# A change to a kernel

A Trainium2 kernel in raw Bass. Each change is traced through the code before it is run; then its result is given, and at the end why.

## The inputs

From the reference program:

~~~python
D_MODEL = 1024
BATCH = 1
SEQ = 256
DEPTH = 2
DEC_BATCH = 8
DEC_SEQ = 1
PAST_LEN = 2048
PAGE_SIZE = 128
N_AB_LAYERS = (DEPTH + 1) // 2
N_C_LAYERS = DEPTH // 2
CHUNK = 64
GLA_HEADS = 4
GLA_DK = D_MODEL // 2 // GLA_HEADS
GLA_DV = D_MODEL // GLA_HEADS
GLA_KEY = GLA_HEADS * GLA_DK
GLA_VAL = GLA_HEADS * GLA_DV
GLA_RANK = 16
GLA_NORMALIZER = 16.0
SSD_INNER = D_MODEL
SSD_HEADDIM = 64
SSD_HEADS = SSD_INNER // SSD_HEADDIM
SSD_STATE = 128
SSD_GROUPS = 2
SSD_CONV = 4
SSD_CONV_DIM = SSD_INNER + 2 * SSD_GROUPS * SSD_STATE
HG_EXPAND = 128
HG_HEADS = D_MODEL // HG_EXPAND
HG_F = HG_HEADS * HG_EXPAND
HG_I = D_MODEL
HG_DI = HG_I // HG_HEADS
N_EXPERTS = 16
N_GROUPS = 4
EXPERTS_PER_GROUP = N_EXPERTS // N_GROUPS
TOP_K = 2
D_FF_EXPERT = 512
ALPHA = (2 * DEPTH) ** 0.25
BETA = (8 * DEPTH) ** -0.25
EPS = 1e-5
AB_SPLITS = (GLA_KEY, GLA_KEY, GLA_VAL, GLA_VAL, GLA_RANK, SSD_INNER, SSD_CONV_DIM, SSD_HEADS)
AB_IN = sum(AB_SPLITS)
C_IN = sum(C_SPLITS)
~~~

The reference program's inputs, by name, type and shape:

~~~text
x_prompt: float32 [1, 256, 1024]
x_sample: float32 [8, 1, 1024]
state_gla: float32 [1, 8, 4, 128, 256]
state_ssd: float32 [1, 8, 16, 128, 64]
state_conv: float32 [1, 8, 3, 1536]
state_hgrn: float32 [1, 8, 8, 128, 128]
w_in_ab: float32 [1, 1024, 5664]
w_gk2: float32 [1, 16, 512]
b_gk2: float32 [1, 512]
gla_norm_w: float32 [1, 256]
conv_w: float32 [1, 4, 1536]
conv_b: float32 [1, 1536]
dt_bias: float32 [1, 16]
a_log: float32 [1, 16]
d_skip: float32 [1, 16]
ssd_norm_w: float32 [1, 1024]
w_out_ab: float32 [1, 2048, 1024]
w_in_c: float32 [1, 1024, 4096]
lower_bounds: float32 [2, 1024]
hg_norm_w: float32 [1, 128]
w_out_c: float32 [1, 1024, 1024]
router_w: float32 [1024, 16]
router_bias: float32 [16]
w_gate: float32 [2, 16, 1024, 512]
w_up: float32 [2, 16, 1024, 512]
w_down: float32 [2, 16, 512, 1024]
ln1_w: float32 [2, 1024]
ln1_b: float32 [2, 1024]
ln2_w: float32 [2, 1024]
ln2_b: float32 [2, 1024]
~~~

## The kernel

This version passes the check below. Parts that the changes do not touch are left out, as marked.

~~~python
from contextlib import ExitStack
import concourse.bass as bass
from concourse import mybir
F32 = mybir.dt.float32
ALU = mybir.AluOpType
ACT = mybir.ActivationFunctionType
AX = mybir.AxisListType.X
P = 128
D = 1024
DC = D // P
NP = 256
NB = 8
T = NP + NB
DEPTH = 2
ALPHA = (2 * DEPTH) ** 0.25
EPS = 1e-5
C = 64
NC = NP // C
# ... lines 19 to 29 left out
NORM_GLA, NORM_SSD, NORM_HG = 256, 512, 128
# ... lines 31 to 42 left out
Q0, K0, VV0, G0, Z0, XS0, B0, C0 = 0, 4, 8, 16, 24, 32, 40, 42
# ... lines 44 to 51 left out
AB_AHEAD, AB_GLA, AB_SSD = 6, 8, 32
HEAD_FEED = (4, 4, 4, 5, 4, 4, 4, 4, 4, 4, 4, 3)
HEAD_POINTS = (sum(HEAD_FEED[:4]), sum(HEAD_FEED[:7]), sum(HEAD_FEED))
AB_POINTS = [AB_GLA] + [(DC * AB_GLA + HEAD_POINTS[2] * h + at) // DC for h in range(4) for at in HEAD_POINTS]
# ... lines 56 to 63 left out
def trunk_program(nc, ins, outs):
# ... lines 65 to 67 left out
    with ExitStack() as ctx:
        def sb(name, shape, dt=F32):
            return ctx.enter_context(nc.sbuf_tensor(name, shape, dt))
        sems = {}
        def sem(name):
            if name not in sems:
                sems[name] = ctx.enter_context(nc.semaphore(name))
            return sems[name]
        bank = [ctx.enter_context(nc.psum_tensor(f"bank{i}", [P, 512], F32)) for i in range(8)]
        ring = sb("ring", [P, SLOTS, SLOT_W])
        xT = sb("xT", [P, DC, T])
        A = sb("A", [P, AB_CHUNKS, T])
        W = sb("W", [P, 10880])
        ident = sb("ident", [P, P])
        ones = sb("ones", [P, P])
# ... lines 83 to 102 left out
        eps_col = sb("eps_col", [P, 1])
        def area(base, *shape):
            n = 1
            for s in shape:
                n *= s
            assert base + n <= W.shape[1]
            v = W[:, base:base + n]
            if len(shape) == 2:
                v = v.rearrange("p (a b) -> p a b", a=shape[0])
            if len(shape) == 3:
                v = v.rearrange("p (a b c) -> p a b c", a=shape[0], b=shape[1])
            return v
# ... lines 115 to 123 left out
        AB_IN0, GLA_ST0, SSD_ST0, AB_OUT0, MOE0 = 0, 11, 13, 15, 19
# ... lines 125 to 139 left out
        C_IN0 = MOE0 + MOE_SLOTS
# ... lines 141 to 143 left out
        MOE1 = C_OUT0 + 2
        def c_in(g):
            return (C_IN0 if g < 4 else C_IN4 - 4) + g
        PLACE = [0, 1, 0, 1, 0, 1, 0, 1, 0, 1, 0, 2, 3, 4, 5, 2, 3, 1, 0]
# ... lines 148 to 154 stand in the diff
        NTH_HALF = [sum(IN_MOE[m] and PLACE[m] == PLACE[n] for m in range(n + 1)) for n in range(len(PLACE))]
        FILLED = ("first_filled", "slot_filled")
# ... lines 157 to 169 left out
        class Steps:
            def __init__(self, eng, name):
                self.eng, self.sem, self.n = eng, sem(name), 0
            def add(self, ins):
                ins.then_inc(self.sem, 1)
                self.n += 1
            def settle(self):
                self.eng.wait_ge(self.sem, self.n)
            def run(self, ins):
                self.add(ins)
                self.settle()
# ... lines 181 to 208 left out
        def _(sp):
# ... lines 210 to 231 left out
            def fill(n, src):
                if n in EXTRA_FREE:
                    name, value = EXTRA_FREE[n]
                    sp.wait_ge(sem(name), value)
                elif BEFORE[n] >= 0:
                    name, value = last_reader(BEFORE[n])
                    sp.wait_ge(sem(name), value)
                sp.dma_start(place_of(n), src).then_inc(sem(f"slot_filled{PLACE[n]}"), 16)
# ... lines 240 to 303 left out
        gkg = sb("gkg", [P, 4, T])
# ... lines 305 to 326 left out
        def head_area(h):
            b = 3072 * (h % 2)
            names = {}
            for i, n in enumerate(["G", "E1", "E2", "EL", "EG", "QD"]):
                names[n] = area(b + 256 * i, NP)
            names["ktm"] = area(b + 1536, NC, P)
            names["vtm"] = area(b + 2048, NC, 256)
            names["vdec"] = area(b + 1536, 256)[DR:DR + NB, :]
            names["kmask"] = area(b + 2048, NB, P)[DR:DR + NB, :, :]
            names["vdec_rows"] = area(b + 1536, 256)[DR:P, :]
            names["kmask_rows"] = area(b + 2048, NB, P)[DR:P, :, :]
# ... lines 338 to 344 stand in the diff
            n0, heads = (HG_ST0, 8) if layer else (GLA_ST0, 4)
# ... lines 346 to 353 stand in the diff
        def c_bank(m):
            return bank[1 + 6 * (m % 2)]
        def dec_update(b, dv):
            at = b * dv % 512
            return bank[6][:, at:at + dv]
# ... lines 359 to 362 left out
        def read_turned(layer, J):
            return bank[4][:, 256:256 + J * NB] if layer else bank[2][:, 400:400 + J * NB]
# ... lines 365 to 391 left out
        def _(pool):
# ... lines 393 to 426 left out
            def clear_rows():
                for h in range(2):
                    hb = head_area(h)
# ... lines 430 to 434 left out
            def store_prompt_state(layer, h, dv, dst_p):
                pool.wait_ge(sem("heads_states_ready"), 4 * layer + h + 1)
                pool.dma_start(dst_p[0, 0, h], ST[:, h % 2, NC - 1, 0:dv]).then_inc(
# ... lines 438 to 441 left out
            def gate_head_gla(h):
# ... lines 443 to 447 left out
                st.settle()
                for j in range(2):
# ... lines 450 to 456 stand in the diff
                st.settle()
                pool.sem_inc(sem("heads_gated"), 1)
            def gate_head_hg(h):
# ... lines 460 to 466 stand in the diff
            def gate_z(first, end):
                for c in range(Z0 + first, Z0 + end):
# ... lines 469 to 536 left out
                if h in (2, 4, 6):
                    gate_head_hg(h // 2 - 1)
# ... lines 539 to 545 stand in the diff
            stage_end(pool, 6)
            expert_start(1)
# ... lines 548 to 552 left out
        def _(pe):
# ... lines 554 to 589 left out
            def gated_heads(layer, nh, dv, qa, ka, va, v_ready, between, fill):
                H0, J = 4 * layer, dv // P
                per = 512 // dv
                F = NB // per
                F0 = 16 * layer
                def turn_v(h):
                    n = H0 + h
# ... lines 597 to 599 left out
                    for c in range(NC):
                        for j in range(J):
                            tr = pe.transpose(bank[c // per][0:C, (c % per) * dv + j * P:(c % per) * dv + (j + 1) * P],
# ... lines 603 to 610 stand in the diff
                    tr.then_inc(sem("heads_rows_turned"), 1)
                def scores(h):
                    hb, n = head_area(h), H0 + h
                    pe.wait_ge(sem("heads_prepared"), n + 1)
# ... lines 615 to 621 stand in the diff
                    mm.then_inc(sem("heads_scores_ready"), 1)
                    for c in range(NC):
                        s = slice(c * C, (c + 1) * C)
                        tr = pe.transpose(bank[3][0:C, c * P:(c + 1) * P], hb["EL"][:, s], ident[:, :])
                    tr.then_inc(sem("heads_k_turned"), 1)
                def update(h):
                    hb = head_area(h)
                    pe.wait_ge(sem("heads_kv_copied"), 3 * (H0 + h) + 3)
                    for c in range(NC):
                        mm = pe.matmul(bank[c // per][:, (c % per) * dv:(c % per + 1) * dv], hb["ktm"][0:C, c, :],
                                       hb["vtm"][0:C, c, 0:dv], start=True, stop=True)
                    mm.then_inc(sem("heads_updates_ready"), 1)
                def decode(h, q):
                    hb, n = head_area(h), H0 + h
                    if q == 0:
                        pe.wait_ge(sem("heads_kmask_ready"), n + 1)
                    for i in quarters(layer, q):
                        if i >= 1:
                            pe.wait_ge(sem("heads_dec_updated"), F0 + F * h + i)
                        for b in range(per * i, per * (i + 1)):
                            mm = pe.matmul(dec_update(b, dv), hb["kmask_rows"][:, b, :], hb["vdec_rows"][:, 0:dv],
                                           start=True, stop=True)
                        mm.then_inc(sem("heads_dec_update_ready"), 1)
                def outputs(h):
                    hb, n = head_area(h), H0 + h
# ... lines 647 to 662 stand in the diff
                        pe.wait_ge(sem("heads_kv_copied"), 3 * n + 6)
                    for i in range(NB // 4):
                        for q in range(4):
                            b = 4 * i + q
                            mm = pe.matmul(bank[3][32 * q:32 * q + 32, i * dv:(i + 1) * dv],
# ... lines 668 to 687 stand in the diff
                turn_rows(0)
                between()
                scores(0)
                update(0)
                for h in range(nh):
                    decode(h, 0)
                    fill(h, 0)
                    if h + 1 < nh:
                        turn_v(h + 1)
                    fill(h, 1)
# ... lines 698 to 704 stand in the diff
                    fill(h, 4)
                    decode(h, 2)
                    fill(h, 5)
                    if h + 1 < nh:
                        turn_rows(h + 1)
                    fill(h, 6)
                    decode(h, 3)
                    fill(h, 7)
                    outputs(h)
                    fill(h, 9)
# ... lines 715 to 723 stand in the diff
                for c in range(NCS):
                    s = slice(c * CS, (c + 1) * CS)
                    pe.transpose(t[:, 16 * c:16 * c + 16], dtT[:, 1, s], ident[0:16, 0:16])
                    pe.transpose(t[:, 32 + 16 * c:48 + 16 * c], dtT[:, 0, s], ident[0:16, 0:16])
                pe.transpose(t[0:NB, 64:80], dtT[:, 0, NP:T], ident[0:16, 0:16])
                for c in range(NCS):
                    pe.matmul(t[:, 80 + 16 * c:96 + 16 * c],
                              dtT[:, 1, (c + 1) * CS - 1:(c + 1) * CS].to_broadcast([16, P]), ident[0:16, 0:16],
                              start=True, stop=True)
                for b in range(NB):
                    mm = pe.matmul(t[:, 112 + 16 * b:128 + 16 * b],
                                   dtT[:, 2, NP + b:NP + b + 1].to_broadcast([16, P]), ident[0:16, 0:16],
# ... lines 736 to 744 left out
            for g in range(2):
# ... lines 746 to 770 left out
                def square_sums(of):
                    pe.wait_ge(sem("ssd_squared"), of + 1)
# ... lines 773 to 843 left out
            def out_part(m, part):
                slot_ready(pe, AB_OUT0 + m // 2)
                w = slot(AB_OUT0 + m // 2, 16)
                for c in part:
                    src = A[:, (VV0 + c) if c < 8 else (XS0 + c - 8), :]
                    if c >= 8:
                        pe.wait_ge(sem("ssd_finished"), c - 7)
                    mm = pe.matmul(out_bank(m)[:, 0:T], w[:, c, (m % 2) * P:(m % 2 + 1) * P], src,
                                   start=(c == 0), stop=(c == 15))
# ... lines 853 to 859 stand in the diff
            out_part(2, gla_half)
# ... lines 861 to 898 left out
            def experts(n0, layer):
# ... lines 900 to 906 left out
                def turn_tokens(i):
                    b, c0 = i // 2, 4 * (i % 2)
                    for c in range(c0, c0 + 4):
                        tr = pe.transpose(bank[4 + i][:, (c % 4) * P:(c % 4 + 1) * P],
                                          xT[:, c, b * P:(b + 1) * P], ident[:, :])
                    tr.then_inc(sem("xtm_turned"), 1)
# ... lines 913 to 961 left out
                def turn_hidden(p):
                    pe.wait_ge(sem("moe_hidden"), p + 2)
                    for f in range(4):
                        tr = pe.transpose(bank[0][:, f * P:(f + 1) * P], hid[:, f * P:(f + 1) * P], ident[:, :])
                    tr.then_inc(sem("moe_turned"), 1)
# ... lines 967 to 989 left out
                def turn_weights(q0):
                    for q in range(q0, q0 + 4):
# ... lines 992 to 996 left out
                        pe.transpose(bank[4 + q % 4][:, NP:T], WS2[0:NB, 2 * q:2 * q + 2, :].rearrange("p e s -> p (e s)"),
                                     ident[0:NB, 0:NB]).then_inc(sem("pt_turned"), 1)
# ... lines 999 to 1025 left out
                with pe.If(flag > 0):
                    pe.wait_ge(sem("over_gates"), 3 * layer + 1)
                    for b in range(2):
                        tr = pe.transpose(bank[7][0:16, b * P:(b + 1) * P], rt[:, 6, b, :], ident[:, :])
                    tr.then_inc(sem("over_gates"), 1)
# ... lines 1031 to 1102 left out
                project_c(m)
            gated_heads(1, 8, 128, lambda h: A[:, h, :], lambda h: A[:, 32 + h, :], lambda h, j: A[:, VAL0 + h, :],
# ... lines 1105 to 1111 stand in the diff
            experts(MOE1, 1)
            norm_squares(3)
            pe.sem_inc(sem("stage_ended"), 1)
        @block.scalar
        def _(act):
# ... lines 1117 to 1124 left out
            def exps(layer, h):
                hb, n = head_area(h), 4 * layer + h
# ... lines 1127 to 1131 left out
                act.activation(hb["E1"], hb["E1"], ACT.Exp).then_inc(sem("heads_exps"), 1)
                act.wait_ge(sem("heads_exps"), n + 1)
            def small_exp():
                act.wait_ge(sem("small_loaded"), 48)
                act.activation(small[:, 2:3], small[:, 1:2], ACT.Exp).then_inc(sem("a_exp"), 1)
            def bound_tanh():
                act.wait_ge(sem("lb_steps"), 2)
                act.activation(lbc[:, 0, :], lbc[:, 2, :], ACT.Tanh, scale=0.5).then_inc(sem("lb_steps"), 1)
            def gate_logs(out, z, n):
# ... lines 1141 to 1143 left out
                act.activation(out, out, ACT.Ln, bias=1.0).then_inc(sem("gates_ln"), 1)
            def dt_exp():
                act.wait_ge(sem("dt_steps"), 1)
                act.activation(dtT[:, 2, :], dtT[:, 1, :], ACT.Exp).then_inc(sem("dt_steps"), 1)
            def take_ab(m):
                c = AB_ORDER[m]
                act.wait_ge(sem("in0_ready"), m + 1)
                if c in GATED:
                    i = GATED.index(c)
                    if i >= 12:
                        act.wait_ge(sem("z_gated"), i - 11)
                    elif i >= 8:
                        act.wait_ge(sem("heads_gated"), (i - 8) // 2 + 1)
                    act.activation(gate_tanh(c), ab_bank(m)[:, 0:T], ACT.Tanh, scale=0.5).then_inc(sem("in0_tanh"), 1)
                act.copy(A[:, c, :], ab_bank(m)[:, 0:T]).then_inc(sem("in0_copied"), 1)
            def conv_tanh(point):
                for c in CONV_FILLS[point]:
                    i = CONV.index(c)
                    act.wait_ge(sem("conv_done"), i + 1)
                    act.activation(A[:, c, :], conv_acc(c), ACT.Tanh).then_inc(sem("conv_tanh"), 1)
            def fill_ab(h, i):
                for m in range(AB_POINTS[3 * h + i], AB_POINTS[3 * h + i + 1]):
# ... lines 1166 to 1171 stand in the diff
            take_ab(1)
            gate_logs(dtT[:, 1, :], dtT[:, 0, :], 1)
            take_ab(2)
            dt_exp()
            take_ab(3)
            exps(0, 0)
# ... lines 1178 to 1184 stand in the diff
                    hb = head_area(h)
                    act.wait_ge(sem("heads_v_turned"), (H0 + h) + 1)
                    for i in range(NC // per):
                        act.copy(hb["vtm"][0:C, per * i:per * (i + 1), 0:dv],
                                 bank[i][0:C, :].rearrange("p (c v) -> p c v", v=dv)).then_inc(sem("heads_kv_copied"), 1)
                    if per == NC:
                        act.sem_inc(sem("heads_kv_copied"), 1)
                def copy_k(h):
                    hb = head_area(h)
                    act.wait_ge(sem("heads_k_turned"), (H0 + h) + 1)
# ... lines 1195 to 1205 stand in the diff
                copy_v(0)
                between()
                copy_k(0)
                for h in range(nh):
# ... lines 1210 to 1231 stand in the diff
                st.add(act.copy(s_tm[:, :, :], t[:, 0:64].rearrange("p (a h) -> p a h", h=16)))
                st.add(act.copy(s_dd[0:NB, :], t[0:NB, 64:80]))
                st.add(act.copy(s_el[:, :, :], t[:, 80:112].rearrange("p (a h) -> p a h", h=16)))
                st.add(act.copy(s_egd[:, :, :], t[:, 112:240].rearrange("p (a h) -> p a h", h=16)))
                st.settle()
# ... lines 1237 to 1243 stand in the diff
            st.add(act.activation(s_w[:, :, :], s_w[:, :, :], ACT.Exp))
            st.add(act.activation(s_el[:, :, :], s_el[:, :, :], ACT.Exp))
            st.settle()
            act.sem_inc(sem("w_steps"), 1)
            for g in range(2):
                act.wait_ge(sem("ssd_turned"), g + 1)
                st.add(act.copy(s_bdec[0:NB, :], bank[7][0:NB, 0:P]))
                st.add(act.copy(s_btm[:, :, :], bank[4][:, 256:512].rearrange("p (c k) -> p c k", k=P)))
                st.settle()
                act.sem_inc(sem("ssd_btm_copied"), 1)
                m0 = AB_SSD + 6 * g
# ... lines 1255 to 1262 stand in the diff
                        e = s_E[:, c, 2 * pr:2 * pr + 2, :]
                        st.add(act.activation(e, e, ACT.Exp))
                    if pr in (0, 2):
                        take_ab(m0 + 1 + pr // 2)
                st.settle()
                act.sem_inc(sem("ssd_exps"), 1)
                take_ab(m0 + 3)
                take_ab(m0 + 4)
                act.wait_ge(sem("ssd_update_ready"), 2 * g + 1)
                st.run(act.copy(s_S[:, 0, :], bank[7][:, :]))
                act.sem_inc(sem("ssd_state0"), 1)
                act.wait_ge(sem("eg_steps"), 2 * g + 1)
                st.run(act.copy(s_eg[:, :], bank[5][:, :]))
                act.sem_inc(sem("eg_steps"), 1)
                for i in range(2):
                    act.wait_ge(sem("ssd_reads_ready"), 2 * g + i + 1)
                    act.copy(s_read[:, i, :], bank[5 + 2 * i][:, :]).then_inc(sem("ssd_reads_copied"), 1)
# ... lines 1280 to 1282 left out
                st.run(act.activation(s_sq[:, :, :], A[:, XS0 + 4 * g:XS0 + 4 * g + 4, :], ACT.Square,
                                      scale=NORM_SSD ** -0.5))
# ... lines 1285 to 1290 left out
            def norm_part(k, bcol, after):
                act.preload_act_table_set("natural_log_exp_and_others")
                for c in range(DC):
                    act.wait_ge(sem("norm_centered"), DC * k + c + 1)
                    act.activation(lnsq[:, c, :], xT[:, c, :], ACT.Square, scale=D ** -0.5).then_inc(
# ... lines 1296 to 1298 left out
                act.activation(lnr[:, :], lnr[:, :], ACT.Exp, scale=-0.5).then_inc(sem("norm_roots"), 1)
# ... lines 1300 to 1306 left out
            def experts(layer):
                E0 = E_N * layer
                act.wait_ge(sem("moe_logits"), 3 * layer + 1)
                act.copy(logits4, bank[2][:, 0:T]).then_inc(sem("moe_logits"), 1)
# ... lines 1311 to 1316 left out
                for i in range(4):
                    act.wait_ge(sem("xtm_turned"), 4 * layer + i + 1)
                    act.copy(xtm[:, i // 2, (i % 2) * 512:(i % 2 + 1) * 512], bank[4 + i][:, :]).then_inc(
# ... lines 1320 to 1327 left out
                def turned(p):
                    act.wait_ge(sem("moe_turned"), p + 1)
                    act.copy(hT, bank[0][:, :]).then_inc(sem("hT_copied"), 1)
                def copies(pair, p):
# ... lines 1332 to 1335 left out
                    act.copy(Y[:, 0:512], bank[4][:, :]).then_inc(sem("y_copied0"), 1)
                def weights_turned(q0):
                    for q in range(q0, q0 + 4):
                        act.wait_ge(sem("pt_turned"), 8 * layer + q + 1)
                        act.copy(PT[:, q, :], bank[4 + q % 4][:, 0:T]).then_inc(sem("pt_copied"), 1)
# ... lines 1341 to 1352 left out
                with act.If(flag > 0):
                    with act.Fori(0, E_N) as e:
# ... lines 1355 to 1357 left out
                        act.copy(ogb, bank[6][:, 0:NP]).then_inc(sem("over_sel"), 1)
# ... lines 1359 to 1371 left out
            def forget_logs():
                act.wait_ge(sem("hg_steps"), 1)
                act.activation(A[:, 8:16, :], A[:, 8:16, :], ACT.Ln).then_inc(sem("hg_steps"), 1)
            def take_c(m):
                c = C_ORDER[m]
                func, scale = ((ACT.Silu, 1.0), (ACT.Tanh, 0.5), (ACT.Copy, 1.0), (ACT.Silu, 1.0))[c // 8]
                act.wait_ge(sem("in1_ready"), m + 1)
                act.activation(A[:, c, :], c_bank(m)[:, 0:T], func, scale=scale).then_inc(sem("in1_copied"), 1)
# ... lines 1380 to 1392 stand in the diff
            experts(1)
# ... lines 1394 to 1396 left out
        def _(dve):
# ... lines 1398 to 1401 left out
            dve.tensor_reduce(quarter[:, :], ident[:, :].rearrange("p (q e) -> p e q", q=4)[:, 0:E_N, :], AX, ALU.add
# ... lines 1403 to 1444 left out
            def conv_silu(c):
                dve.wait_ge(sem("conv_tanh"), CONV.index(c) + 1)
# ... lines 1447 to 1455 left out
            def fill_ab(h, i):
# ... lines 1457 to 1460 left out
            def gated_heads(layer, nh, dv, qa, ka, ga, oa, scale, q_ready, fill):
                H0, J = 4 * layer, dv // P
# ... lines 1463 to 1466 left out
                def prep(h):
                    hb = head_area(h)
# ... lines 1469 to 1475 left out
                def prods(h):
                    hb = head_area(h)
                    dve.wait_ge(sem("heads_exps"), (H0 + h) + 1)
# ... lines 1479 to 1483 left out
                    st.add(dve.scalar_tensor_tensor(hb["QD"], q[:, 0:NP], scale, hb["EG"], ALU.mult, ALU.mult))
                    st.settle()
                    dve.sem_inc(sem("heads_prepared"), 1)
                def decode_rows(h):
                    hb, n = head_area(h), H0 + h
# ... lines 1489 to 1496 left out
                    dve.sem_inc(sem("heads_kmask_ready"), 1)
                def mask(h):
                    dve.wait_ge(sem("heads_scores_ready"), (H0 + h) + 1)
# ... lines 1500 to 1503 left out
                def states(h):
                    hb, n = head_area(h), H0 + h
# ... lines 1506 to 1508 left out
                    for c in range(NC):
                        u = bank[c // per][:, (c % per) * dv:(c % per + 1) * dv]
                        if c == 0:
                            st.run(dve.tensor_copy(ST[:, h % 2, 0, 0:dv], u))
                        else:
                            st.run(dve.scalar_tensor_tensor(ST[:, h % 2, c, 0:dv], ST[:, h % 2, c - 1, 0:dv],
                                                            hb["EG"][:, (c + 1) * C - 1:(c + 1) * C], u, ALU.mult, ALU.add))
                    dve.sem_inc(sem("heads_states_ready"), 1)
                def decode(h, q):
                    if h == 0 and q % 2 == 0:
                        slot_ready(dve, (HG_ST0 if layer else GLA_ST0) + q // 2)
                    for i in quarters(layer, q):
                        dve.wait_ge(sem("heads_dec_update_ready"), F0 + F * h + i + 1)
                        for b in range(per * i, per * (i + 1)):
                            s = decode_state(layer, h, b)
# ... lines 1524 to 1543 stand in the diff
                mask(0)
                decode_rows(0)
                dve.wait_ge(sem("dec_exps"), layer + 1)
                states(0)
                for h in range(nh):
                    decode(h, 0)
                    if h + 1 < nh:
# ... lines 1551 to 1557 stand in the diff
                    decode(h, 2)
                    if h + 1 < nh:
                        decode_rows(h + 1)
                    if h + 2 < nh:
# ... lines 1562 to 1590 stand in the diff
            st.run(dve.tensor_tensor(s_w[:, :, :], s_el[:, :, :], s_tm[:, 0:2, :], ALU.subtract))
            dve.sem_inc(sem("w_steps"), 1)
            dve.wait_ge(sem("w_steps"), 2)
            st.run(dve.tensor_tensor(s_w[:, :, :], s_w[:, :, :], s_tm[:, 2:4, :], ALU.mult))
            for g in range(2):
                hs = slice(8 * g, 8 * g + 8)
                def per_head(a, n, w=64):
                    return a.rearrange("p (h o) -> p h o", o=1).to_broadcast([n, 8, w])
                h8 = lambda t: t.rearrange("p (h v) -> p h v", h=8)
                dve.wait_ge(sem("ssd_turned"), g + 1)
                for c in range(NCS):
                    xp = h8(bank[1 + c][:, :])
                    st.add(dve.tensor_tensor(h8(s_xdt[:, c, :]), xp, per_head(s_tm[:, 2 + c, hs], P), ALU.mult))
                    st.add(dve.tensor_tensor(h8(s_xw[:, c, :]), xp, per_head(s_w[:, c, hs], P), ALU.mult))
# ... lines 1605 to 1614 left out
                def sums_read(of):
                    dve.wait_ge(sem("ssd_square_sums"), of + 1)
                    st.run(dve.tensor_scalar(gkg[:, of, :], bank[3][:, 0:T], EPS, None, ALU.add))
                    dve.sem_inc(sem("ssd_normed"), 1)
                def distances(pr):
# ... lines 1620 to 1625 left out
                    st.settle()
# ... lines 1627 to 1637 left out
                decode_states(4)
                if g == 0:
# ... lines 1640 to 1647 stand in the diff
                    st.run(dve.tensor_tensor(s_E[:, c, :, :], s_E[:, c, :, :],
                                             s_g0[:, c, :].rearrange("p (o t) -> p o t", o=1).to_broadcast([P, 8, P]), ALU.mult))
# ... lines 1650 to 1653 left out
                st.run(dve.tensor_tensor(h8(s_S[:, 1, :]), h8(s_S[:, 0, :]), per_head(s_el[:, 1, hs], P), ALU.mult))
# ... lines 1655 to 1688 left out
            def layer_norm(k, src, wcol, bcol):
# ... lines 1690 to 1694 left out
                def scale(c):
# ... lines 1696 to 1803 left out
            def experts(layer):
# ... lines 1805 to 1839 left out
                with dve.If(flag > 0):
# ... lines 1841 to 1843 left out
                    with dve.Fori(0, E_N) as e:
                        x = E0 + e
                        dve.tensor_copy(osel, ident[0:16, bass.ds(e, 1)].to_broadcast([16, P])).then_inc(sem("over_sel"), 1)
# ... lines 1847 to 1955 left out
~~~

## The check

Each version is built for the chip and then run in the instruction-level simulator with its race detector on. The run must end, and the outputs must be finite and agree with the reference within bounds. A version can fail by a data race, a semaphore race, a deadlock, NaN or inf, wrong values, a read of memory that it has not written, or a refusal by the build. The simulator fills memory that was never written with NaN and refuses most reads of bytes that still belong to an earlier tile.

## Change 1, to the kernel above

~~~diff
--- before.py
+++ after.py
@@ -148,7 +148,7 @@
         PLACE += [(4, 5, 2, 3, 1, 0, SLOTS)[k % 7] for k in range(MOE_SLOTS)]
         PLACE += [4, 5, 2, 3, 1, 0, 4, 5, 2, 3, 4, 5]
         PLACE += [(2, 3, SLOTS, 1, 0, 4, 5)[k % 7] for k in range(MOE_SLOTS)]
-        EXTRA_FREE = {MOE0 + 6: ("out0_ready", 8), MOE1 + 2: ("heads_finished", 2)}
+        EXTRA_FREE = {MOE0 + 6: ("out0_ready", 8), MOE1 + 2: ("heads_gated", 12)}
         NTH = [PLACE[:n + 1].count(PLACE[n]) for n in range(len(PLACE))]
         HALF_W = SLOT_W // 2
         IN_MOE = [MOE0 <= n < C_IN0 or n >= MOE1 for n in range(len(PLACE))]
@@ -338,7 +338,8 @@
             return names
         SC = area(6144, 2, NP)
         ST = W[:, 6656:8704].rearrange("p (i c v) -> p i c v", i=2, c=NC)
-        SQ = area(8704, 2, T)
+        HSQ = area(8704, 512)
+        hms = sb("hms", [P, 2, 4])
         QS = area(9232, 2, NB)
         READ = area(9248, 512)
         def decode_state(layer, h, b):
@@ -346,8 +347,9 @@
             return states(n0 + b // HALF, heads)[:, b % HALF, h, :]
         def ssd_state(g, b):
             return states(SSD_ST0 + b // HALF, 16)[:, b % HALF, 8 * g:8 * g + 8, :]
-        def means(layer):
-            return gkg[:, :, :] if layer == 0 else A[:, 8:16, :]
+        def tokens(layer, dv):
+            flat = A[:, Z0:Z0 + 2, :].rearrange("p a t -> p (a t)")[:, 0:512] if layer == 0 else HSQ[:, 256:512]
+            return flat.rearrange("p (i v) -> p i v", v=dv)
         every32 = ident[:, :].rearrange("p (q r) -> p q r", r=32)[:, :, 0]
         def c_copied(eng, chunk):
             eng.wait_ge(sem("in1_copied"), C_ORDER.index(chunk) + 1)
@@ -450,7 +452,8 @@
                     g = A[:, G0 + 2 * h + j, :]
                     st.add(pool.tensor_tensor(g, g, gate_tanh(G0 + 2 * h + j), ALU.mult))
                 st.settle()
-                pool.wait_ge(sem("heads_squared"), h + 1)
+                pool.wait_ge(sem("heads_out_placed"), h + 1)
+                pool.wait_ge(sem("heads_reads_placed"), h + 1)
                 for j in range(2):
                     o = A[:, VV0 + 2 * h + j, :]
                     st.add(pool.tensor_tensor(o, o, A[:, G0 + 2 * h + j, :], ALU.mult))
@@ -460,7 +463,8 @@
                 c_copied(pool, OGATE0 + h)
                 g = A[:, OGATE0 + h, :]
                 st.run(pool.tensor_scalar(g, g, cols[:, V_HGN:V_HGN + 1], None, ALU.mult))
-                pool.wait_ge(sem("heads_squared"), 4 + h + 1)
+                pool.wait_ge(sem("heads_out_placed"), 4 + h + 1)
+                pool.wait_ge(sem("heads_reads_placed"), 4 + h + 1)
                 o = A[:, 16 + h, :]
                 st.run(pool.tensor_tensor(o, o, g, ALU.mult))
                 pool.sem_inc(sem("heads_gated"), 1)
@@ -539,7 +543,7 @@
             for h in range(3, 8):
                 gate_head_hg(h)
             prompt_states_stored(12)
-            pool.wait_ge(sem("heads_out_ready"), 12)
+            pool.wait_ge(sem("heads_reads_ready"), 12)
             store_states(HG_ST0, 8, hg_s, "hg_stored")
             stage_end(pool, 5)
             norm_adds(2, V_LN1B + 8)
@@ -603,8 +607,6 @@
                                               va(h, j)[:, c * C:(c + 1) * C], ident[:, :])
                     tr.then_inc(sem("heads_v_turned"), 1)
                 def turn_rows(h):
-                    if h >= 2:
-                        pe.wait_ge(sem("heads_normed"), H0 + h - 1)
                     for j, rows in enumerate([ka(h)] + [va(h, j) for j in range(J)]):
                         tr = pe.matmul(bank[2][DR:DR + NB, j * P:(j + 1) * P], rows[:, NP:T], ident[:, :], start=True,
                                        stop=True)
@@ -615,7 +617,7 @@
                     if h >= 1:
                         pe.wait_ge(sem("heads_scores_masked"), n)
                     if h >= 2:
-                        pe.wait_ge(sem("heads_normed"), n - 1)
+                        pe.wait_ge(sem("heads_reads_placed"), n - 1)
                     for c in range(NC):
                         s = slice(c * C, (c + 1) * C)
                         mm = pe.matmul(score_bank(layer)[0:C, s], hb["E2"][:, s], hb["E1"][:, s], start=True, stop=True)
@@ -647,16 +649,21 @@
                     pe.wait_ge(sem("heads_scores_masked"), n + 1)
                     pe.wait_ge(sem("heads_states_ready"), n + 1)
                     if h >= 1:
-                        pe.wait_ge(sem("heads_out_copied"), n)
-                        pe.wait_ge(sem("heads_squared"), n)
-                    for j in range(J):
-                        for c in range(NC):
-                            s = slice(c * C, (c + 1) * C)
-                            o = bank[5][:, j * NP + c * C:j * NP + (c + 1) * C]
-                            pe.matmul(o, hb["vtm"][0:C, c, j * P:(j + 1) * P], SC[0:C, h % 2, s], start=True, stop=(c == 0))
+                        pe.wait_ge(sem("heads_out_placed"), n)
+                    for i in range(2):
+                        o = [bank[5][C * k:C * k + C, i * dv:(i + 1) * dv] for k in range(2)]
+                        for k in range(2):
+                            c = 2 * i + k
+                            mm = pe.matmul(o[k], SC[0:C, h % 2, c * C:(c + 1) * C], hb["vtm"][0:C, c, 0:dv],
+                                           start=True, stop=(c == 0))
+                        for k in range(2):
+                            c = 2 * i + k
                             if c > 0:
-                                pe.matmul(o, ST[:, h % 2, c - 1, j * P:(j + 1) * P], hb["QD"][:, s], start=False, stop=True)
-                        if j == 0:
+                                mm = pe.matmul(o[k], hb["QD"][:, c * C:(c + 1) * C], ST[:, h % 2, c - 1, 0:dv],
+                                               start=False, stop=True)
+                        if i == 1:
+                            mm.then_inc(sem("heads_out_ready"), 1)
+                        else:
                             fill(h, 8)
                     pe.wait_ge(sem("heads_dec_updated"), F0 + F * (h + 1))
                     if h + 1 < nh:
@@ -668,20 +675,19 @@
                                            QS[:, h % 2, b:b + 1].to_broadcast([P, 32]), decode_state(layer, h, b),
                                            start=True, stop=True)
                     mm.then_inc(sem("heads_reads_ready"), 1)
-                def turn_reads(h):
-                    pe.wait_ge(sem("heads_reads_copied"), (H0 + h) + 1)
+                def turn_out(h):
+                    n = H0 + h
+                    pe.wait_ge(sem("heads_scaled"), n + 1)
                     for i in range(NB // 4):
                         for j in range(J):
                             mm = pe.matmul(read_turned(layer, J)[:, j * NB + 4 * i:j * NB + 4 * i + 4],
                                            READ[:, i * dv + j * P:i * dv + (j + 1) * P], every32, start=True, stop=True)
-                    mm.then_inc(sem("heads_out_ready"), 1)
-                def sums(h):
-                    n = H0 + h
-                    pe.wait_ge(sem("heads_kmask_ready"), n + 2 if h + 1 < nh else n + 1)
-                    pe.wait_ge(sem("heads_squared"), n + 1)
+                    mm.then_inc(sem("heads_reads_turned"), 1)
                     for j in range(J):
-                        mm = pe.matmul(bank[2][:, 0:T], ones[:, :], SQ[:, j, :], start=(j == 0), stop=(j == J - 1))
-                    mm.then_inc(sem("heads_square_sums"), 1)
+                        for i in range(2):
+                            tr = pe.transpose(bank[5][:, j * NP + i * P:j * NP + (i + 1) * P],
+                                              tokens(layer, dv)[:, i, j * P:(j + 1) * P], ident[:, :])
+                    tr.then_inc(sem("heads_out_turned"), 1)
                 turn_v(0)
                 if layer == 0:
                     feed(4)
@@ -698,7 +704,7 @@
                     decode(h, 1)
                     fill(h, 2)
                     if h >= 1:
-                        sums(h - 1)
+                        turn_out(h - 1)
                     fill(h, 3)
                     if h + 1 < nh:
                         scores(h + 1)
@@ -715,9 +721,8 @@
                     if h + 1 < nh:
                         update(h + 1)
                     fill(h, 10)
-                    turn_reads(h)
                     fill(h, 11)
-                sums(nh - 1)
+                turn_out(nh - 1)
             def decays_token_major():
                 pe.wait_ge(sem("dt_steps"), 2)
                 t = bank[6]
@@ -853,7 +858,7 @@
                 if part[-1] == 15:
                     mm.then_inc(sem("out0_ready"), 1)
             gla_half, ssd_half = list(range(8)), list(range(8, 16))
-            pe.wait_ge(sem("gla_finished"), 1)
+            pe.wait_ge(sem("heads_gated"), 4)
             out_part(0, gla_half)
             out_part(1, gla_half)
             square_sums(1)
@@ -1105,7 +1110,7 @@
                         lambda h: c_copied(pe, VAL0 + h), lambda: project_c(11), feed_c)
             pe.sem_inc(sem("stage_ended"), 1)
             def head_ready(c):
-                pe.wait_ge(sem("heads_finished"), 1 if c < 7 else 2)
+                pe.wait_ge(sem("heads_gated"), 4 + c + 1)
             out_project(C_OUT0, 2, 8, lambda c: A[:, 16 + c, :], "out1", 2, head_ready)
             norm_squares(2)
             pe.sem_inc(sem("stage_ended"), 1)
@@ -1166,6 +1171,12 @@
                     take_ab(m)
                 if 3 * h + i >= 2:
                     conv_tanh(3 * h + i - 2)
+            def late_ab(h):
+                for m in range(AB_POINTS[3 * h + 2], AB_POINTS[3 * h + 3]):
+                    take_ab(m)
+                    if m == AB_POINTS[3 * h + 3] - 1:
+                        conv_tanh(3 * h)
+                    yield
             small_exp()
             take_ab(0)
             gate_logs(gka[:, :, :], gkz[:, :, :], 1)
@@ -1178,7 +1189,7 @@
             take_ab(4)
             take_ab(5)
             bound_tanh()
-            def gated_heads(layer, nh, dv, between, fill):
+            def gated_heads(layer, nh, dv, between, fill, late_fill):
                 H0, J = 4 * layer, dv // P
                 per = 512 // dv
                 def copy_v(h):
@@ -1195,11 +1206,24 @@
                     act.copy(hb["ktm"][0:C, :, :], bank[3][0:C, :].rearrange("p (c k) -> p c k", k=P)).then_inc(
                         sem("heads_kv_copied"), 1)
                 def squares(h):
-                    act.wait_ge(sem("heads_out_copied"), (H0 + h) + 1)
-                    o = A[:, (VV0 + 2 * h if layer == 0 else 16 + h):(VV0 + 2 * h if layer == 0 else 16 + h) + J, :]
-                    st.add(act.activation(SQ[:, 0:J, :], o, ACT.Square, scale=dv ** -0.5))
-                    st.settle()
-                    act.sem_inc(sem("heads_squared"), 1)
+                    n = H0 + h
+                    act.wait_ge(sem("heads_out_ready"), n + 1)
+                    act.activation(HSQ[:, 0:2 * dv], bank[5][:, 0:2 * dv], ACT.Square, scale=dv ** -0.5).then_inc(
+                        sem("heads_squared"), 1)
+                    act.wait_ge(sem("heads_reads_ready"), n + 1)
+                    act.activation(READ[:, 0:2 * dv], bank[3][:, 0:2 * dv], ACT.Square, scale=dv ** -0.5).then_inc(
+                        sem("heads_squared"), 1)
+                def roots(h):
+                    n = H0 + h
+                    act.preload_act_table_set("natural_log_exp_and_others")
+                    act.wait_ge(sem("heads_sums"), n + 1)
+                    st.run(act.activation(hms[:, h % 2, :], hms[:, h % 2, :], ACT.Ln, bias=eps_col[:, :]))
+                    act.activation(hms[:, h % 2, :], hms[:, h % 2, :], ACT.Exp, scale=-0.5).then_inc(sem("heads_roots"), 1)
+                def place_out(h):
+                    o0 = VV0 + 2 * h if layer == 0 else 16 + h
+                    act.wait_ge(sem("heads_out_turned"), H0 + h + 1)
+                    act.copy(A[:, o0:o0 + J, 0:NP], bank[5][:, 0:J * NP].rearrange("p (j t) -> p j t", j=J)).then_inc(
+                        sem("heads_out_placed"), 1)
                 exps(layer, 1)
                 st.run(act.activation(decx[:, 0:nh, :], (gkg[:, 0:4, NP:T] if layer == 0 else A[:, 8:16, NP:T]), ACT.Exp))
                 act.sem_inc(sem("dec_exps"), 1)
@@ -1210,22 +1234,20 @@
                     if h + 1 < nh:
                         copy_v(h + 1)
                     fill(h, 0)
+                    if h >= 1:
+                        place_out(h - 1)
                     if h + 1 < nh:
                         copy_k(h + 1)
                     fill(h, 1)
                     if h + 2 < nh:
                         exps(layer, h + 2)
-                    fill(h, 2)
+                    late = late_fill(h)
+                    next(late)
                     squares(h)
-                    if layer == 1 and h == nh - 2:
-                        roots(layer, nh, 0, nh - 1)
-                if layer == 1:
-                    roots(layer, nh, nh - 1, nh)
-            def roots(layer, nh, h0, h1):
-                act.wait_ge(sem("heads_normed"), 4 * layer + h1)
-                of = means(layer)[:, h0:h1, :]
-                st.run(act.activation(of, of, ACT.Ln))
-                act.activation(of, of, ACT.Exp, scale=-0.5).then_inc(sem("heads_roots"), 1)
+                    next(late)
+                    roots(h)
+                    next(late)
+                place_out(nh - 1)
             def copy_decays():
                 act.wait_ge(sem("tm_steps"), 1)
                 t = bank[6]
@@ -1237,7 +1259,7 @@
                 act.sem_inc(sem("tm_steps"), 1)
                 take_ab(6)
                 take_ab(7)
-            gated_heads(0, 4, 256, copy_decays, fill_ab)
+            gated_heads(0, 4, 256, copy_decays, fill_ab, late_ab)
             conv_tanh(10)
             stage_end(act, 1)
             act.wait_ge(sem("w_steps"), 1)
@@ -1255,8 +1277,6 @@
                 take_ab(m0)
                 if g == 0:
                     conv_tanh(11)
-                else:
-                    roots(0, 4, 0, 4)
                 for pr in range(4):
                     act.wait_ge(sem("ssd_diffs"), 4 * g + pr + 1)
                     for c in range(NCS):
@@ -1380,13 +1400,18 @@
             def fill_c(h, i):
                 for m in range(C_POINTS[3 * h + i], C_POINTS[3 * h + i + 1]):
                     take_c(m)
+            def late_c(h):
+                yield
+                fill_c(h, 2)
+                yield
+                yield
             for m in range(9):
                 take_c(m)
             forget_logs()
             take_c(9)
             exps(1, 0)
             take_c(10)
-            gated_heads(1, 8, 128, lambda: take_c(11), fill_c)
+            gated_heads(1, 8, 128, lambda: take_c(11), fill_c, late_c)
             stage_end(act, 5)
             norm_part(2, V_LN1B + 8, "sigmoid_and_others")
             stage_end(act, 6)
@@ -1524,20 +1549,29 @@
                             up = dve.scalar_tensor_tensor(s, s, decx[:, h, b:b + 1], dec_update(b, dv),
                                                           ALU.mult, ALU.add)
                         up.then_inc(sem("heads_dec_updated"), 1)
-                def copy_reads(h):
-                    dve.wait_ge(sem("heads_reads_ready"), (H0 + h) + 1)
-                    dve.tensor_copy(READ[:, 0:2 * dv], bank[3][:, 0:2 * dv]).then_inc(sem("heads_reads_copied"), 1)
-                def finish(h):
-                    dve.wait_ge(sem("heads_out_ready"), (H0 + h) + 1)
-                    o = oa(h)
-                    st.add(dve.tensor_copy(o[:, :, 0:NP], bank[5][:, 0:J * NP].rearrange("p (j t) -> p j t", j=J)))
-                    st.add(dve.tensor_copy(o[:, :, NP:T], read_turned(layer, J).rearrange("p (j b) -> p j b", j=J)))
+                def sums(h):
+                    n = H0 + h
+                    for i, squares in enumerate((HSQ, READ)):
+                        dve.wait_ge(sem("heads_squared"), 2 * n + i + 1)
+                        red = dve.tensor_reduce(hms[:, h % 2, 2 * i:2 * i + 2],
+                                                squares[:, 0:2 * dv].rearrange("p (i v) -> p i v", v=dv), AX, ALU.add)
+                        st.add(red)
                     st.settle()
-                    dve.sem_inc(sem("heads_out_copied"), 1)
-                def norm(h):
-                    dve.wait_ge(sem("heads_square_sums"), (H0 + h) + 1)
-                    st.run(dve.tensor_scalar(ga(h), bank[2][:, 0:T], EPS, None, ALU.add))
-                    dve.sem_inc(sem("heads_normed"), 1)
+                    dve.sem_inc(sem("heads_sums"), 1)
+                def scaled(h):
+                    dve.wait_ge(sem("heads_roots"), H0 + h + 1)
+                    for i in range(2):
+                        st.add(dve.tensor_scalar(READ[:, i * dv:(i + 1) * dv], bank[3][:, i * dv:(i + 1) * dv],
+                                                 hms[:, h % 2, 2 + i:3 + i], None, ALU.mult))
+                    for i in range(2):
+                        st.add(dve.tensor_scalar(tokens(layer, dv)[:, i, :], bank[5][:, i * dv:(i + 1) * dv],
+                                                 hms[:, h % 2, i:i + 1], None, ALU.mult))
+                    st.settle()
+                    dve.sem_inc(sem("heads_scaled"), 1)
+                def place_reads(h):
+                    dve.wait_ge(sem("heads_reads_turned"), H0 + h + 1)
+                    dve.tensor_copy(oa(h)[:, :, NP:T], read_turned(layer, J).rearrange("p (j b) -> p j b", j=J)).then_inc(
+                        sem("heads_reads_placed"), 1)
                 prep(0)
                 prep(1)
                 prods(0)
@@ -1551,7 +1585,7 @@
                         prods(h + 1)
                     decode(h, 1)
                     if h >= 1:
-                        norm(h - 1)
+                        place_reads(h - 1)
                     fill(h, 0)
                     if h + 1 < nh:
                         mask(h + 1)
@@ -1562,29 +1596,15 @@
                         prep(h + 2)
                     fill(h, 1)
                     decode(h, 3)
-                    copy_reads(h)
+                    sums(h)
                     if h + 1 < nh:
                         states(h + 1)
-                    finish(h)
+                    scaled(h)
                     fill(h, 2)
-                def finish_heads(hs):
-                    last = hs[-1] + 1
-                    dve.wait_ge(sem("heads_roots"), 1 + layer * (2 if last == nh else 1))
-                    dve.wait_ge(sem("heads_gated"), H0 + last)
-                    for h in hs:
-                        st.add(dve.tensor_tensor(oa(h), oa(h), ga(h).rearrange("p (o t) -> p o t", o=1).to_broadcast([P, J, T]),
-                                                 ALU.mult))
-                    st.settle()
                 if layer == 0:
                     convs(3 * nh)
-                    norm(nh - 1)
-                    return finish_heads
-                finish_heads(range(nh - 1))
-                dve.sem_inc(sem("heads_finished"), 1)
-                norm(nh - 1)
-                finish_heads([nh - 1])
-                dve.sem_inc(sem("heads_finished"), 1)
-            finish_gla = gated_heads(0, 4, 256, lambda h: A[:, Q0 + h, :], lambda h: A[:, K0 + h, :], lambda h: gkg[:, h, :],
+                place_reads(nh - 1)
+            gated_heads(0, 4, 256, lambda h: A[:, Q0 + h, :], lambda h: A[:, K0 + h, :], lambda h: gkg[:, h, :],
                         lambda h: A[:, VV0 + 2 * h:VV0 + 2 * h + 2, :], HEAD_SCALE,
                         lambda h: chunk_copied(dve, Q0 + h, K0 + h), fill_ab)
             stage_end(dve, 1)
@@ -1640,8 +1660,6 @@
                     convs(13)
                     convs(14)
                 else:
-                    finish_gla(range(4))
-                    dve.sem_inc(sem("gla_finished"), 1)
                     sums_read(0)
                 dve.wait_ge(sem("ssd_exps"), g + 1)
                 for c in range(NCS):
~~~

### Trace

**Step 1, inventory.**
- EXTRA_FREE for MOE1+2: `heads_finished` 2 becomes `heads_gated` 12.
- SQ (W 8704, 528 columns) becomes HSQ (512). `hms` [P,2,4] is new.
- `tokens` replaces `means`: Z0 and Z0+1 of A in layer 0, HSQ[256:512] in layer 1.
- Pool gates wait on `heads_out_placed` and `heads_reads_placed`; the HG state store waits on `heads_reads_ready` 12.
- PE: `turn_rows` loses its wait, `scores` waits on `heads_reads_placed`, and `outputs` writes bank 5 token-major. `turn_out` replaces `turn_reads` and `sums`. Output projections wait on `heads_gated`.
- ACT: squares from banks 5 and 3, per-head `roots`, `place_out`, and generators `late_ab`/`late_c`.
- DVE: `sums`, `scaled`, `place_reads`; `finish_heads` is gone.

**Step 2, space and views.** HSQ ends at 9216 and QS starts at 9232. The Z view flattens 2×264=528 and takes 512, split as 2×256. Layer 1 squares use HSQ[0:256] and tokens use 256:512. `hms` adds 32 bytes per partition. No overlap.

**Step 3, output arithmetic.** Old: `vtm`^T·SC gives [v,t]. New: lhsT=SC[0:64, chunk], rhs=vtm[0:64,c,0:dv] gives [t,v]. Chunk c=2i+k lands on partitions 64k at columns i·dv, so block i holds tokens 128i to 128i+127. The state term has lhsT QD and rhs ST: also [t,v].

**Step 4, do the start flags erase an open sum?** The Trainium skill's PSUM page says a start clears the bank in the quadrants written. For i=1, k=0 opens quadrants 0–1, k=1 opens 2–3, then both accumulate. The i=0 groups are already finished, and no start in its quadrants falls between a group's open and its add. Layer 0, i=0: c=0 stops alone, c=1 accumulates. Sums stay whole.

**Step 5, normalisation.** Square with scale dv^-0.5, reduced over v, is the mean square. Ln takes `bias=eps_col`, then Exp(-0.5). Columns 0,1 of `hms` serve bank 5 blocks and 2,3 serve bank 3 rows (token 4i+q, replicated 32 times). `every32` selects rows 0,32,64,96. All 128 partitions of banks 5 and 3 are written first. Gate multiplication commutes with this scale.

**Step 6, counts.** `heads_squared` rises by two per head, both on ACT; DVE waits 2n+1 and 2n+2. At n=0: 1,2; at n=11: 23,24. The ACT write of `hms` in `roots` follows `heads_sums`; DVE reads it after `heads_roots`. The Ln/Exp pair has `st.run` between.

**Step 7, buffer reuse.** Could squares(h+1) overwrite READ while PE turns head h? ACT runs `place_out(h)` first, waiting on `heads_out_turned`, attached to the last transpose after the READ matmuls; matmuls complete in order. DVE's scaled(h+1) reaches tokens only after `heads_roots`(h+1), behind that same ACT wait. HSQ is rewritten after ACT has waited `heads_sums`. QD, QS and ST of head h are freed to DVE through its `heads_squared` waits, since ACT first waited `heads_out_ready` and `heads_reads_ready`.

**Step 8, bank 5.** outputs(h) waits `heads_out_placed` n, which is head h-1. PE transposes wait `heads_scaled`, so DVE has read everything. The removed `heads_squared` wait is implied.

**Step 9, banks 2, 3 and 4.** In layer 0, place_reads(h-1) reads bank 2 columns 400:416 while turn_rows(h+1) could write bank 2. The removed wait raises the question. Before turn_rows(h+1), scores(h+1) for h≥1 waits `heads_reads_placed` H0+h, exactly head h-1. turn_out(h-1) versus decode_rows(h): PE already waited `heads_kmask_ready` in decode(h,0), and mask(h) precedes decode_rows(h) on DVE. Bank 3: k turning of head h+1 sits behind the same placed wait.

**Step 10, generators.** AB_POINTS: HEAD_POINTS are 17, 29, 48, so the points run 8,10,11,14,16,17,20 and on to 32. Each late range has three chunks (11–13, 17–19), matching three `next` calls; the last also runs conv_tanh(3h). `late_c` yields three times. No StopIteration.

**Step 11, cycles.** Head 0: chunk 11 completes in fill 7, 12 in fill 9, 13 in fill 11. ACT takes 11 before squares; 12 needs fill 9, after outputs; 13 follows roots. DVE's sums(h) needs nothing from these takes among the printed waits. Could prep(h+2) need a late chunk? exps(h+2) already preceded the late fill on ACT and depends on prep(h+2), so that dependence would have hung before. In layer 1, `fill_c(h,2)` moves behind squares. The two c banks allow a+1 to proceed while chunk a is uncopied; if C_POINTS follow the same fill pattern, a+2 starts only after outputs. C_POINTS is left out.

**Step 12, gates and tails.** `heads_gated` 12 implies both placements of every head. PE's c=7 waits 12, so only projections m=0 to 3 can overlap place_out(7) on bank 5 and place_reads(7) on bank 4. The banks of m=0 to 3 are left out. The first SSD write of bank 5 against ACT's place_out(3) likewise rests on unprinted waits. AB_ORDER is left out too; Z chunks taken after the heads leave the tokens view free, and their writer ACT follows place_out(3). Any layer 0 store wait on `heads_out_ready` is unseen.

**Step 13, the HG store.** `heads_reads_ready` 12 follows PE's wait for all decode updates and the reads themselves, so the store sees final states.

**Step 14, forecast.** No printed line yields a fault. The riskiest new access is the bank 2 read in place_reads beside turn_rows, closed by `pe.wait_ge(sem("heads_reads_placed"), n - 1)`. Residual risk is a bank race at the stage tails. The version should pass.

Verdict before the run: it passes the check (chance of passing: 69 in 100).

### Result

The version failed with a data race.

~~~text
PsumBankConflict: PSUM bank conflict (core 0): PE WRITE(bank2) and the earlier DVE READ(bank2) both use PSUM bank 2, partitions 0-31, and nothing orders them: the earlier instruction is DVE instruction #244 and engine PE is only synchronized with DVE instructions through #243.
Prior Instruction I-6837 : DVE TensorCopy wait:S[heads_reads_turned]>=4 out=[dt.float32@A_set+3952:[[11616, 128], [264, 2], [1, 8]]] in=[dt.float32@bank2_set+400:[[512, 128], [1, 16]]]  update:S[heads_reads_placed]++1
Current Instruction I-1588 :  PE Matmult out=[dt.float32@bank2_set:[[512, 128], [1, 128]]] in=[dt.float32@ident_set:[[128, 128], [1, 128]], dt.float32@A_set+8576:[[11616, 128], [1, 128]]] start_tensor_calc=True stop_tensor_calc=True is_transpose=True tile_size=(128, 128) tile_position=(0, 0) 
~~~

## Trying a fix

DVE instruction #244, waiting on `heads_reads_turned` >= 4, reads bank 2 from column 400 and writes A at 3952 = 14*264 + 256, chunk `VV0 + 6`: layer 0's `place_reads(3)`. The PE transpose into bank 2 reads A at 8576 = 32*264 + 128, chunk `XS0`, likely the first SSD turn. PE knows DVE only through #243. In the loop `scores` waits `heads_reads_placed`, but no head follows head 3. The change's closing `turn_out(nh - 1)` starts this read and nothing makes PE await it. The repair must order PE behind it. `place_out(nh - 1)` leaves the same gap on bank 5. Waits after the closing `turn_out` cover both layers; the SSD writes are unprinted.

~~~diff
--- before.py
+++ after.py
@@ -724,4 +724,6 @@
                     fill(h, 11)
                 turn_out(nh - 1)
+                pe.wait_ge(sem("heads_reads_placed"), H0 + nh)
+                pe.wait_ge(sem("heads_out_placed"), H0 + nh)
             def decays_token_major():
                 pe.wait_ge(sem("dt_steps"), 2)
~~~

Counts reach 4 and 12, one per head, so PE passes only after the last bank 2 or 4 read and the last bank 5 read. Both placements need only PE work already issued: the final `turn_out` and the fills before it. A cycle would need `convs(12)` to depend on later PE work; #243, directly before the read, is already behind PE, which speaks against that. The main remaining risk is a second hidden race in unprinted stage code. Chance of passing: 80 in 100.

The patched version passed the check.

The run confirms that the PE waits order the reported bank 2 pair; the patched version was not run on a chip. They cure the fault and keep the change. Given up is any overlap of PE's next stage with the last placements, so there may be more order than needed. The bank 5 wait and the layer 1 counts were not tested alone. "The same gap on bank 5" is a guess, since the first SSD write of that bank and its waits are left out. A wait directly before the first reusing write would also serve.

## Why change 1 failed

The Trainium skill's PSUM page gives the rule: a sequencer's increment can follow dispatch rather than completion, and two engines must be ordered by bank and quadrant, whatever the columns.

Before the change, `finish` ended with `st.settle()` and `norm` with `st.run(...)`. DVE therefore waited for its own reads before it went on to `stage_end(dve, 1)`. The new last copy carries only its own increment, so a bare `sem_inc` that DVE gives later without such a wait or an explicit drain in between does not stand for it. The body of `stage_end` and the waits before the SSD turn are left out; the message shows only that they reach #243 and not #244.

On a chip this is a real hazard: an overlap raises PSUM_COLLISION and readers mostly get wrong data (not run).

The trace in hindsight. The false step is 14, in its forecast that no printed line yields a fault and that the version should pass. The wait it named, `pe.wait_ge(sem("heads_reads_placed"), n - 1)`, does close the reads that a later `turn_rows` could meet. It stands in `scores` under `if h >= 2`, so in layer 0 its largest value is 3-1=2, which covers heads 0 and 1 only. Step 9 traced the loop and never followed bank 2 past `turn_out(nh - 1)`.

Step 12 saw the sibling risk, ACT's `place_out(3)` on bank 5, but set it aside for unprinted waits and did not ask what the removed tail had done. The deleted lines show settled ends against a bare `.then_inc` in `place_reads` and `place_out`. The printed `xp = h8(bank[1 + c][:, :])` shows that the SSD stage uses bank 2 as well. No run reported the bank 5 pair, so it stays a possible second race, which the patched version also orders.

The recounted numbers of steps 6 and 10 (`heads_squared` 23 and 24, AB_POINTS, the late chunks) hold.

To carry over. When a change replaces a settled last instruction of a stage with one that only increments its semaphore, check the last trip: something must order its completion before another engine next uses that PSUM bank. A wait for its final count, before the stage-end signal or before that use, is one way; a wait on another completion that is ordered after it also serves.
